# A change to a kernel

A Trainium2 kernel in Tile. Each change is traced through the code before it is run; then its result is given, and at the end why.

## The inputs

From the reference program:

~~~python
D_MODEL = 1024
BATCH = 1
SEQ = 1024
DEPTH = 1
CHUNK = 64
D_MIX = D_MODEL
HEAD_DIM = 64
GROUP_W = D_MIX // 4
A_GROUPS = GROUP_W // HEAD_DIM
A_BLOCK = 128
B_HEADS = GROUP_W // HEAD_DIM
B_PREV_CHUNKS = 8
B_BAND = (B_PREV_CHUNKS + 1) * CHUNK
REL_CLIP = 128
C_HEADS = GROUP_W // HEAD_DIM
IDX_HEADS = 8
IDX_DIM = 64
TOPK_MAX = 256
Q_BLOCK = 128
T5_BUCKETS = 32
T5_MAX_DIST = 128
N_MEM = 256
M_HEADS = GROUP_W // HEAD_DIM
DEEPNORM_ALPHA = (2 * DEPTH) ** 0.25
DEEPNORM_BETA = (8 * DEPTH) ** -0.25
LN_EPS = 1e-5
SPLITS = (GROUP_W, GROUP_W, GROUP_W,
          GROUP_W, GROUP_W, GROUP_W, GROUP_W,
          GROUP_W, GROUP_W, GROUP_W, GROUP_W,
          IDX_HEADS * IDX_DIM, IDX_DIM, IDX_HEADS,
          GROUP_W, GROUP_W)
D_IN = sum(SPLITS)
kernel_name = "hybrid_streaming_gmlp_band_dsa_mem"
_first_inputs = setup_inputs
_narrow_inputs = setup_inputs
~~~

The reference program's inputs, by name, type and shape:

~~~text
x: float32 [1, 1024, 1024]
mem: float32 [1, 256, 1024]
ln_in_g: float32 [1024]
ln_in_b: float32 [1024]
w_in: float32 [1, 1024, 3912]
b_in: float32 [1, 3912]
a_ln_g: float32 [1, 256]
a_ln_b: float32 [1, 256]
a_ws: float32 [1, 4, 128, 128]
a_bs: float32 [1, 4, 128]
b_rel: float32 [1, 4, 257]
t5_table: float32 [32, 4]
w_mem_kv: float32 [1, 1024, 512]
w_out: float32 [1, 1024, 1024]
b_out: float32 [1, 1024]
ln_g: float32 [1, 1024]
ln_b: float32 [1, 1024]
~~~

## The kernel

This version passes the check below. Parts that the changes do not touch are left out, as marked.

~~~python
import math
from contextlib import ExitStack
import numpy as np
import concourse.bass as bass
import concourse.tile as tile
from concourse import mybir
from concourse.masks import make_identity
from concourse._compat import with_exitstack
F32 = mybir.dt.float32
F32R = mybir.dt.float32r
F16 = mybir.dt.float16
BF16 = mybir.dt.bfloat16
U16 = mybir.dt.uint16
F8 = mybir.dt.int8
U32 = mybir.dt.uint32
AF = mybir.ActivationFunctionType
ALU = mybir.AluOpType
AX = mybir.AxisListType
PSUM = bass.MemoryType.PSUM
DRAM = bass.MemoryType.DRAM
P = 128
NB = 8
KT = 8
SEQ = 1024
DM = 1024
EPS = 1e-5
ALPHA = 2.0 ** 0.25
NEG = -1e30
LOW = -2e38
PSHIFT = 14.0 * math.log(2.0)
TOPK = 256
C0_FIRST, LATE = (0, 1, 6, 7, 5), "17 16 15 14 04 13 03 12 02 11 10"
HR = 2
BOOST_Q = 2000
WH = (0, 0)
MHB = 2
LAG_O = 14
OB, LB = 400, 0
LG_AT = 0
PRELOAD = (6,)
FIRST_LOADS = "xgmxmwxwx"
ML_V = (6,)
HR_V = 6
LB_V = (7, 6)
HR_S4 = 3
WO_V = 0
LAG, LAG_T, LAG_S, LAG_C = 22, 15, 4, 6
INDEX_ORDER, EARLY = "h0 q2 h1 q3 h2 h3", "a0 a1 m0 m1"
B0_ORDER, B1_ORDER, C0_PROJ = "g0 v1 g1 k0 k1", "q0 q1 k0 k1 v0 g0 v1 g1", "k0 k1 q0 q1 v0 g0 v1 g1"
RATES = (48, 64, 64, 64)
PRI = 10 ** 6
PACE = ((10,), (8,), (9,), (10,), (15,))
MASKS = (6, 7, 5), (4, 3, 2)
C1_STEPS = 40
C1_ORDER, C1_HELD, HELD_PARTS, HELD_STEPS = "k0 k1 v1 q1 v0 g1", "q0 g0", 5, 16
OUT_FROM, OUT_PER = 3, 1
S4, EV, WB, SB, BOOST = 8, 4, 5, 4, 400
TB = 4
INDEX_GROUPS = (2, 3), (4,), (5,), (6,), (7,)
BANKS = {"pp": 2, "qk": 2, "pt": 3, "pv": 1}
A_U, A_V, A_G, B_Q, B_K, B_V, B_G = 0, 256, 512, 768, 1024, 1280, 1536
C_Q, C_K, C_V, C_G, I_Q, I_K, I_W, M_Q, M_G = 1792, 2048, 2304, 2560, 2816, 3328, 3392, 3400, 3656
def f32(ap):
    return ap.bitcast(F32)
@with_exitstack
def tile_trunk(ctx, tc, x, mem, ln_in_g, ln_in_b, w_in, b_in, a_ln_g, a_ln_b, a_ws, a_bs,
               b_rel_rev, t5_table, w_mem, w_out, b_out, ln_g, ln_b, bucket1h, out):
    nc = tc.nc
    G, SP = nc.gpsimd, nc.sync
    class Engine:
        def __init__(self, engine):
            self.engine, self.after, self.last = engine, None, None
        def __getattr__(self, name):
            op = getattr(self.engine, name)
            def run(*a, **k):
                ins = op(*a, **k)
                self.last = ins.ins
                if self.after is not None:
                    tc.add_manual_dep(ins.ins, self.after.name, mybir.DependencyInfo(
                        mybir.DependencyClass.NoSync, mybir.DependencyReason.DATA), reason="filler")
                return ins
            return run
    PE, V, S = Engine(nc.tensor), Engine(nc.vector), Engine(nc.scalar)
    def run(steps):
        while True:
            try:
                next(steps)
            except StopIteration as e:
                return e.value
    cp = ctx.enter_context(tc.tile_pool(name="cp", bufs=1))
    gp = ctx.enter_context(tc.tile_pool(name="gp", bufs=1))
    ps = ctx.enter_context(tc.tile_pool(name="ps", bufs=1, space=PSUM))
    dp = ctx.enter_context(tc.tile_pool(name="dp", bufs=1, space=DRAM))
    ident = cp.tile([P, P], F32, name="ident")
    make_identity(nc, ident)
    mhalf = cp.tile([P, 1], F32, name="mhalf")
    V.memset(mhalf, -0.5)
    shift1 = cp.tile([P, 1], F32, name="shift1")
    V.memset(shift1, PSHIFT)
    one = cp.tile([P, 1], BF16, name="one")
    S.activation(one, mhalf, AF.Copy, scale=-2.0)
    def bcast(t, vec):
        n = vec.shape[-1]
        SP.dma_start(out=t, in_=bass.AP(tensor=vec.tensor, offset=vec.offset, ap=[[0, P], [1, n]]))
    def rstd_of(var, tmp):
        G.tensor_scalar(tmp, var, EPS, 0.0, ALU.add, ALU.add)
        G.tensor_tensor(tmp, tmp, mhalf, ALU.pow)
    col = {}
    bias = cp.tile([P, 31], F32, name="bias")
    hbias = cp.tile([P, 31], F32, name="hbias")
    spans = ((0, 26, P), (I_K, 1, 72), (M_Q, 4, P))
    for c0, n, _ in spans:
        for t in range(n):
            col[c0 + t * P] = len(col)
    def load_biases():
        V.memset(hbias, 0.0)
        for c0, n, m in spans:
            a = col[c0]
            SP.dma_start(out=bias[:m, a:a + n], in_=b_in[c0:c0 + n * m].rearrange("(t p) -> p t", p=m))
            V.tensor_scalar(hbias[:m, a:a + n], bias[:m, a:a + n], 0.5, None, ALU.mult)
    h_dram = [dp.tile([P, DM], F32, name=f"h_dram{r}") for r in range(NB)]
    gate_dram = [[dp.tile([P, 512], F32, name=f"gate{k}_{i}") for i in range(2)] for k in range(KT)]
    mix_dram = [dp.tile([P, KT, P], F32, name=f"mix{r}") for r in range(NB)]
    rows_dram = {g: dp.tile([4, 384], F32, name=f"rows_dram{g}") for g in "BC"}
    near_dram = {g: dp.tile([P, 4, 384], F32, name=f"near_dram{g}") for g in "BC"}
    hT = [[gp.tile([P, KT, 512], F32R, tag="big", bufs=4, name=f"hT{part}{i}") for part in "hl"] for i in range(2)]
    def hh(k, a, b):
        return hT[a // 512][0][:, k, a % 512:a % 512 + b - a]
    def hl(k, a, b):
        return hT[a // 512][1][:, k, a % 512:a % 512 + b - a]
    def s4(name, dt=F32R, shape=(P, SEQ)):
        return gp.tile(list(shape), dt, tag="s4", bufs=S4, name=name)
    def small(shape, name, bufs=3):
        return gp.tile(list(shape), F32, tag=name, bufs=bufs, name=name)
    def lane(base):
        was = tc.cur_priority
        tc.cur_priority = base
        return was
    ep = ctx.enter_context(ExitStack())
    E = ep.enter_context(tc.tile_pool(name="ep", bufs=1))
    def ev(name, bufs=EV):
        return E.tile([P, 512], F32, tag="ev", bufs=bufs, name=name)
    def bank(tag, name=None):
        return ps.tile([P, 512], F32, tag=tag, bufs=BANKS[tag], name=name or tag)
    loads = []
    def wblock(w, c0, m=P):
        raw = E.tile([P, KT, P], F32, tag="raw", bufs=2, name="raw")
        loads.append(SP.dma_start(out=raw[:, :, :m], in_=w[:, c0:c0 + m].rearrange("(k p) c -> p k c", p=P)).ins)
        ts = []
        if m < P:
            narrow = [gp.tile([P, 2, KT // 2, m], F32R, tag=tag, bufs=1, name="wnar") for tag in ("planes", "score6")]
        for q in range(2):
            t = E.tile([P, 2, 4, P], F32R, tag="w", bufs=WB, name="wblk") if m == P else narrow[q]
            r = raw[:, 4 * q:4 * q + 4, :m]
            if WH[0] <= len(loads) < WH[1]:
                G.tensor_scalar(t[:, 0], r, 1.0, 0.0, ALU.mult, ALU.add)
            else:
                S.activation(t[:, 0], r, AF.Copy)
            G.tensor_sub(t[:, 1], r, f32(t[:, 0]))
            ts.append(t)
        return ts
    def project(t, a, b, m=P, hi=hh, lo=hl, tag="pp"):
        acc = bank(tag, "acc")
        for k in range(KT):
            wh, wl = t[k // 4][:, 0, k % 4, :m], t[k // 4][:, 1, k % 4, :m]
            PE.matmul(acc[:m, :b - a], wh, hi(k, a, b), start=(k == 0), stop=False)
            PE.matmul(acc[:m, :b - a], wh, lo(k, a, b), start=False, stop=False)
            PE.matmul(acc[:m, :b - a], wl, hi(k, a, b), start=False, stop=(k == KT - 1))
            yield
        return acc
    HALVES = ((0, 512), (512, 1024))
    def silu_of(acc, bcol):
        hb = hbias[:, bcol:bcol + 1]
        xh, t = ev("xh"), ev("t")
        S.activation(xh, acc, AF.Identity, bias=hb, scale=0.5)
        S.activation(t, acc, AF.Tanh, bias=hb, scale=0.5)
        V.scalar_tensor_tensor(t, t, 1.0, xh, ALU.add, ALU.mult)
        return t
    def gelu_of(acc, bcol):
        xh, t = ev("xh"), ev("t")
        S.activation(xh, acc, AF.Identity, bias=hbias[:, bcol:bcol + 1], scale=0.5)
        S.activation(t, xh, AF.Square)
        G.tensor_scalar(t, t, 4 * 0.044715, 1.0, ALU.mult, ALU.add)
        G.tensor_mul(t, t, xh)
        S.activation(t, t, AF.Tanh, scale=2.0 * math.sqrt(2.0 / math.pi))
        V.scalar_tensor_tensor(t, t, 1.0, xh, ALU.add, ALU.mult)
        return t
    def v_parts(vT, dst, nblk, tag="pp"):
        pt = bank(tag, "vt")
        for j in range(nblk):
            PE.transpose(pt[:, j * P:(j + 1) * P], vT[:, j * P:(j + 1) * P], ident)
        src = pt[:, :nblk * P].rearrange("p (r h d) -> p r h d", r=nblk, h=2)
        res = ev("vr")
        rest = res[:, :nblk * P].rearrange("p (r h d) -> p r h d", r=nblk, h=2)
        S.activation(dst[:, :, :, 0, :], src, AF.Copy)
        V.tensor_sub(rest, src, dst[:, :, :, 0, :])
        S.activation(dst[:, :, :, 1, :], rest, AF.Copy)
        G.tensor_sub(dst[:, :, :, 2, :], rest, dst[:, :, :, 1, :])
    def two_heads(q, k, pieces):
        last = None
        for accs, c, n, qs, ks in pieces:
            for t, (x, y) in enumerate(((q[0], k[0]), (q[1], k[0]), (q[0], k[1]))):
                for odd in range(2):
                    rows = slice(64 * odd, 64 * odd + 64)
                    ins = PE.matmul(accs[odd][:, c:c + n], x[rows, qs:qs + P], y[rows, ks:ks + n],
                                    start=(t == 0), stop=(t == 2))
                    if last is not None:
                        tc.add_manual_dep(ins.ins, last.name, mybir.DependencyInfo(
                            mybir.DependencyClass.NoSync, mybir.DependencyReason.DATA), reason="in turn")
                    last = ins.ins
    def two_banks():
        return bank("qk"), bank("pt", "qk")
    def pieces_of(n):
        return {640: ((0, 384), (384, 640)), 768: ((0, 384), (384, 768)), 896: ((0, 384), (384, 896)),
                1024: ((0, 512), (512, 1024))}.get(n, ((0, n),))
    g_in = s4("g_in", F32)
    b_col = cp.tile([P, KT], F32, name="b_col")
    mT = [s4(f"mT{i}", F32R, (P, 4, 256)) for i in range(4)]
    def x_load(rb):
        tag = ("S", "S", "S", "S", "s4", "score7", "v3", "v3")[rb]
        xt = gp.tile([P, DM], F32, tag=tag, bufs={"S": SB, "v3": 2, "s4": S4}.get(tag, 1), name="xt")
        SP.dma_start(out=xt, in_=x[rb * P:(rb + 1) * P, :])
        return xt
    def x_rows(rb, xt):
        st = E.tile([P, 2, 6], F32, tag="st", bufs=2, name="st")
        V.bn_stats(st[:, 0], xt[:, :512])
        V.bn_stats(st[:, 1], xt[:, 512:])
        mv = E.tile([P, 2], F32, tag="mv", bufs=2, name="mv")
        V.bn_aggr(mv, st)
        rs = E.tile([P, 1], F32, tag="rs", bufs=2, name="rs")
        with tc.high_priority(offset=BOOST):
            rstd_of(mv[:, 1:2], rs)
        V.scalar_tensor_tensor(xt, xt, mv[:, 0:1], g_in, ALU.subtract, ALU.mult)
        with tc.high_priority(offset=BOOST):
            S.activation(xt, xt, AF.Copy, scale=rs)
    def x_parts(half, xts):
        high, rest = hT[half]
        for k in range(KT):
            pt = bank(("pt", "qk")[k % 2], "xT")
            for j in range(4):
                PE.transpose(pt[:, j * P:(j + 1) * P], xts[j][:, k * P:(k + 1) * P], ident)
            begin = S.activation(high[:, k, :], pt, AF.Identity, bias=b_col[:, k:k + 1])
            end = V.scalar_tensor_tensor(rest[:, k, :], pt, b_col[:, k:k + 1], f32(high[:, k, :]), ALU.add, ALU.subtract)
        return end.ins, begin.ins
    def mem_load(r):
        mt = s4("mt", F32)
        SP.dma_start(out=mt, in_=mem[r * P:(r + 1) * P, :])
        return mt
    def mem_parts(r, mt):
        for q in range(2):
            pt = bank("pt")
            for j in range(4):
                k = 4 * q + j
                PE.transpose(pt[:, j * P:(j + 1) * P], mt[:, k * P:(k + 1) * P], ident)
            src, dst = pt.rearrange("p (a b) -> p a b", a=4), slice(r * P, (r + 1) * P)
            S.activation(mT[q][:, :, dst], src, AF.Copy)
            V.tensor_sub(mT[2 + q][:, :, dst], src, f32(mT[q][:, :, dst]))
    def mhi(k, a, b):
        return mT[k // 4][:, k % 4, a:b]
    def mlo(k, a, b):
        return mT[2 + k // 4][:, k % 4, a:b]
    def gate_half(t, c0, kt, i, tag="pp"):
        acc = yield from project(t, *HALVES[i], tag=tag)
        with tc.high_priority(offset=BOOST):
            g = silu_of(acc, col[c0])
        SP.dma_start(out=gate_dram[kt][i], in_=g)
    def parts_half(t, c0, parts, a, b, boost=BOOST):
        hi, lo = parts
        acc = yield from project(t, a, b)
        n, bc = b - a, bias[:, col[c0]:col[c0] + 1]
        with tc.high_priority(offset=boost):
            S.activation(hi[:, a:b], acc[:, :n], AF.Identity, bias=bc)
            V.scalar_tensor_tensor(lo[:, a:b], acc[:, :n], bc, f32(hi[:, a:b]), ALU.add, ALU.subtract)
    farB = cp.tile([P, 384], BF16, name="farB")
    V.memset(farB, 0.0)
    V.memset(farB[64:128, 0:64], NEG)
    xts, mts, w_kv = [], [], []
    for what in FIRST_LOADS:
        if what == "x":
            xts.append(x_load(len(xts)))
        if what == "m":
            mts.append(mem_load(len(mts)))
        if what == "w":
            w_kv.append(wblock(w_mem, len(w_kv) * P))
        if what == "g":
            bcast(g_in, ln_in_g)
    SP.dma_start(out=b_col, in_=ln_in_b.rearrange("(t p) -> p t", p=P))
    load_biases()
    for r in range(2):
        mem_parts(r, mts[r])
    for rb in range(4):
        x_rows(rb, xts[rb])
    def kv_of_mem(i):
        t = ev("kv")
        for pair in range(2):
            acc = run(project(w_kv[2 * i + pair], 0, 256, P, mhi, mlo))
            S.activation(t[:, pair * 256:pair * 256 + 256], acc[:, :256], AF.Copy)
            if not i:
                w_kv.append(wblock(w_mem, 256 + pair * P))
        return t
    km = kv_of_mem(0)
    first_half = x_parts(0, xts)
    vm = kv_of_mem(1)
    wik = wblock(w_in, I_K, 72)
    wmg = wblock(w_in, M_G)
    ikh = s4("ikh")
    ikl = s4("ikl")
    iwT = s4("iwT", F32)
    def ik_half(a, b):
        acc = run(project(wik, a, b, 72))
        bk = col[I_K]
        with tc.high_priority(offset=BOOST):
            for lo in (0, 64):
                S.activation(ikh[lo:lo + 64, a:b], acc[0:64, :], AF.Identity, bias=bias[0:64, bk:bk + 1])
            S.activation(iwT[64:72, a:b], acc[64:72, :], AF.Identity, bias=bias[64:72, bk:bk + 1])
            for lo in (0, 64):
                V.scalar_tensor_tensor(ikl[lo:lo + 64, a:b], acc[0:64, :], bias[0:64, bk:bk + 1],
                                       f32(ikh[0:64, a:b]), ALU.add, ALU.subtract)
    with tc.issue_after(loads[3]):
        xts += [x_load(rb) for rb in range(4, NB)]
    ik_half(0, 512)
    with tc.issue_after(first_half[0]):
        for rb in range(4, NB):
            x_rows(rb, xts[rb])
    run(gate_half(wmg, M_G, 6, 0, "pv"))
    second_half = x_parts(1, xts[4:])
    v3m_t = s4("v3m", BF16, (P, 2048))
    v3m = [v3m_t[:, 768 * i:768 * i + 768].rearrange("p (r h t d) -> p r h t d", r=2, h=2, t=3) for i in range(2)]
    for pair in range(2):
        v_parts(vm[:, pair * 256:pair * 256 + 256], v3m[pair], 2)
    ik_half(512, 1024)
    run(gate_half(wmg, M_G, 6, 1, "pv"))
    iw = cp.tile([P, NB, 8], F32, name="iw")
    km_t = s4("km", F32R, (P, 2, 2, 256))
    kmem = [(km_t[:, 0, i, :], km_t[:, 1, i, :]) for i in range(2)]
    with tc.issue_after(second_half[0]), tc.issue_after(second_half[1]):
        S.activation(km_t[:, 0], km.rearrange("p (i n) -> p i n", i=2), AF.Copy)
        V.tensor_sub(km_t[:, 1], km.rearrange("p (i n) -> p i n", i=2), f32(km_t[:, 0]))
    def near_table(g, t):
        SP.dma_start(out=rows_dram[g], in_=t)
        SP.dma_start(out=near_dram[g], in_=rows_dram[g].unsqueeze(0).to_broadcast([P, 4, 384]))
    def table_loads():
        rev, oh = ev("rev")[:4, :257], ev("oh")[:32, :384]
        tab = E.tile([32, 4], F32, name="tab")
        SP.dma_start(out=rev, in_=b_rel_rev)
        SP.dma_start(out=oh, in_=bucket1h)
        SP.dma_start(out=tab, in_=t5_table)
        return rev, oh, tab
    def tables(rev, oh, tab):
        nbt = ev("nbt")[:4, :384]
        V.memset(nbt, 0.0)
        V.tensor_scalar(nbt[:, 127:383], rev[:, 0:256], rev[:, 0:1], 8.0, ALU.subtract, ALU.mult)
        near_table("B", nbt)
        ptc = bank("pv", "oh")
        PE.matmul(ptc[:4, :384], tab, oh, start=True, stop=True)
        nct = ev("nct")[:4, :384]
        V.tensor_copy(nct, ptc[:4, :384])
        near_table("C", nct)
    RBS = list(range(2, NB))
    score = {rb: gp.tile([P, (rb + 1) * P], F32, name=f"score{rb}", tag=f"score{rb}") for rb in RBS}
    def iq_tile(j):
        t = wblock(w_in, I_Q + j * P)
        q = [s4("iqh"), s4("iql")]
        for a, b in ((256, 512), (512, 1024)):
            run(parts_half(t, I_Q + j * P, q, a, b, BOOST_Q))
        return q
    def index_heads(j, q):
        for rbs in INDEX_GROUPS:
            rs = {rb: [gp.tile([P, 1024], F32, tag="S", bufs=SB, name="relu") for _ in range(2)] for rb in rbs}
            pieces = [(rb, a, b, two_banks()) for rb in rbs for a, b in pieces_of((rb + 1) * P)]
            two_heads(q, (ikh, ikl), [(accs, 0, b - a, rb * P, a) for rb, a, b, accs in pieces])
            for rb, a, b, accs in pieces:
                for odd in range(2):
                    S.activation(rs[rb][odd][:, a:b], accs[odd][:, :b - a], AF.Relu, scale=0.125)
            for rb in rbs:
                n = (rb + 1) * P
                for odd in range(2):
                    h = 2 * j + odd
                    r = rs[rb][odd]
                    if h == 0:
                        V.tensor_scalar(score[rb], r[:, :n], iw[:, rb, h:h + 1], None, ALU.mult)
                    else:
                        V.scalar_tensor_tensor(score[rb], r[:, :n], iw[:, rb, h:h + 1], score[rb], ALU.mult, ALU.add)
    def gelu_half(t, c0, i):
        acc = yield from project(t, *HALVES[i])
        with tc.high_priority(offset=BOOST):
            return gelu_of(acc, col[c0])
    def gate_of_a(p):
        wu, wg = wblock(w_in, A_U + p * P), wblock(w_in, A_G + p * P)
        for i in range(2):
            u = yield from gelu_half(wu, A_U + p * P, i)
            acc = yield from project(wg, *HALVES[i], tag="pv")
            with tc.high_priority(offset=BOOST):
                g = silu_of(acc, col[A_G + p * P])
                G.tensor_mul(u, u, g)
            SP.dma_start(out=gate_dram[p][i], in_=u)
    table_parts = table_loads()
    iqs = [iq_tile(0)]
    with tc.issue_after(loads[-1]):
        for rb in range(NB):
            SP.dma_start(out=h_dram[rb], in_=xts[rb])
    tables(*table_parts)
    iqs.append(iq_tile(1))
    ptw = bank("pv", "iwt")
    for rb in range(NB):
        PE.transpose(ptw[:, rb * 8:rb * 8 + 8], iwT[64:72, rb * P:(rb + 1) * P], ident[64:72, 64:72])
    S.activation(iw, ptw[:, :64].rearrange("p (a b) -> p a b", a=NB), AF.Copy, scale=8.0 ** -0.5)
    wg7 = []
    def gates_of(order):
        for what, j in order.split():
            if what == "a":
                yield from gate_of_a(int(j))
            if what == "m":
                wg7.append(wg7[0] if wg7 else wblock(w_in, M_G + P))
                yield from gate_half(wg7[0], M_G + P, 7, int(j))
    for what, j in INDEX_ORDER.split():
        j = int(j)
        if what == "q":
            iqs.append(iq_tile(j))
        if what == "h":
            index_heads(j, iqs[j])
        run(gates_of(f"{what}{j}"))
        if what == "h" and j == 3:
            for rb in RBS:
                V.memset(score[rb][0:64, (rb + 1) * P - 64:(rb + 1) * P], LOW)
    def spread(pt, n):
        t = gp.tile([P, 10, P], F16, tag="pT", bufs=TB, name="pT")
        ph, pl = [t[:, a:a + 4].rearrange("p j q -> p (j q)") for a in (0, 4)]
        S.activation(ph[:, :n], pt[:, :n], AF.Copy)
        V.tensor_sub(pl[:, :n], pt[:, :n], ph[:, :n])
        return [ph[:, j * P:(j + 1) * P] for j in range(n // P)], [pl[:, j * P:(j + 1) * P] for j in range(n // P)]
    def turned(sc, n):
        row, nb = sc.bitcast(F16), n // P
        both = 4 * n <= 2048
        high, rest = row[:, 2 * n:3 * n], row[:, 3 * n:4 * n] if both else row[:, :n]
        G.tensor_scalar(high, sc[:, :n], 1.0, 0.0, ALU.mult, ALU.add)
        G.tensor_sub(rest, sc[:, :n], high)
        t = gp.tile([P, 10, P], F16, tag="pT", bufs=TB, name="pT")
        if both:
            SP.dma_start_transpose(out=t[:, :2 * nb, :], in_=row[:, 2 * n:4 * n])
        else:
            SP.dma_start_transpose(out=t[:, :nb, :], in_=high)
            SP.dma_start_transpose(out=t[:, nb:2 * nb, :], in_=rest)
        return [t[:, j] for j in range(nb)], [t[:, nb + j] for j in range(nb)]
    def pv_mm(pv, j, ph, pl, v3, first, last):
        PE.matmul(pv[:, j * 192:j * 192 + 192], ph, v3.rearrange("p t d -> p (t d)"),
                  start=first, stop=False)
        PE.matmul(pv[:, j * 192:j * 192 + 128], pl, v3[:, 0:2].rearrange("p t d -> p (t d)"),
                  start=False, stop=last)
    done = []
    def normalized(pv, rsum, kt):
        ri = small([P, 2], "ri")
        V.reciprocal(ri, rsum)
        o = small([P, 2, 64], "o", 2)
        done.append(V.tensor_reduce(o, pv[:, :384].rearrange("p (h t d) -> p h d t", h=2, t=3), AX.X, ALU.add).ins)
        for odd in range(2):
            S.activation(o[:, odd], o[:, odd], AF.Copy, scale=ri[:, odd:odd + 1])
        return o
    def gated(o, gate, dst):
        pt = bank("pt")
        PE.transpose(pt[:, :P], o.rearrange("p h d -> p (h d)"), ident)
        V.tensor_mul(dst, pt[:, :P], gate)
    def gate_of(kt, rb):
        t = gp.tile([P, P], F32, tag="gate", bufs=2, name="gate")
        SP.dma_start(out=t, in_=gate_dram[kt][rb // 4][:, (rb % 4) * P:(rb % 4 + 1) * P])
        return t
    def store_mix(kt, rb, t):
        SP.dma_start(out=mix_dram[rb][:, kt, :], in_=t)
    class Item:
        def __init__(self, scores, turn, values, close=None):
            self.scores, self.turn, self.values, self.close = scores, turn, values, close
    def parts_of(items):
        n = len(items)
        parts = []
        for t in range(n + 3):
            now, prev, prev2, prev3 = [items[t - d] if 0 <= t - d < n else None for d in range(4)]
            if now:
                parts.append(now.scores)
            if prev2:
                parts.append(prev2.values[-1])
            if prev:
                parts.append(prev.turn[0])
            if prev3 and prev3.close:
                parts.append(prev3.close)
            if prev:
                for turn, values in zip(prev.turn[1:], prev.values):
                    parts += [turn, values]
        return parts
    def parts_behind(items, d):
        n = len(items)
        parts = []
        for t in range(n + d + 1):
            now, then, past = [items[t - e] if 0 <= t - e < n else None for e in (0, d, d + 1)]
            if now:
                parts.append(now.scores)
            if then:
                parts.append(then.values[0])
            if past:
                parts.append(past.close)
            if then:
                parts += then.values[1:]
        return parts
    marks = []
    class Filler:
        def __init__(self, steps, engines, lag, priority=None):
            self.steps, self.engines, self.lag, self.owed, self.left = steps, engines, lag, 0.0, True
            self.priority = priority
        def take(self, n):
            self.owed += n
            while self.left and self.owed >= 1:
                self.owed -= 1
                if len(marks) >= self.lag:
                    for e in self.engines:
                        e.after = marks[-self.lag][e]
                if self.priority is not None:
                    was = lane(self.priority)
                self.left = next(self.steps, run) is not run
                if self.priority is not None:
                    self.priority = lane(was)
                for e in self.engines:
                    e.after = None
        def finish(self):
            while self.left:
                self.take(1)
    def mark():
        marks.append({e: e.last for e in (PE, V, S)})
    def weave(parts, steps=None, n=0, pacing=(), lag=LAG):
        fillers = [(Filler(steps, (PE,), lag), n)] if steps else []
        for part in parts:
            part()
            mark()
            for f, n in (*fillers, *pacing):
                f.take(n / len(parts))
        for f, _ in fillers:
            f.finish()
    def mix_of_m(pair, rbs, q):
        d = {}
        def scores():
            accs = two_banks()
            two_heads(q, kmem[pair], [(accs, 256 * r, 256, rb * P, 0) for r, rb in enumerate(rbs)])
            nb = small([P, 2, 2], "nb2")
            for odd in range(2):
                V.tensor_reduce(nb[:, odd], accs[odd].rearrange("p (r n) -> p r n", r=2), AX.X, ALU.max)
            S.activation(nb, nb, AF.Identity, bias=shift1, scale=-0.125)
            for r in range(2):
                d["rsum", r] = small([P, 2], "rsum", 5)
                sc = gp.tile([P, 1024], F32, tag="S", bufs=SB, name="sc")
                for odd in range(2):
                    S.activation(sc[:, odd * 256:odd * 256 + 256], accs[odd][:, 256 * r:256 * r + 256], AF.Exp,
                                 bias=nb[:, odd, r:r + 1], scale=0.125, accum_out=d["rsum", r][:, odd:odd + 1])
                d["p", r] = turned(sc, 512)
        def values(r):
            ph, pl = d["p", r]
            pv = bank(("pv", "pt")[r], "pv")
            for odd in range(2):
                for i in range(2):
                    pv_mm(pv, odd, ph[2 * odd + i], pl[2 * odd + i], v3m[pair][:, i, odd], i == 0, i == 1)
            d["o", r] = normalized(pv, d["rsum", r], 6)
        def close():
            for r, rb in enumerate(rbs):
                t = small([P, P], "mix", 2)
                gated(d["o", r], gate_of(6 + pair, rb), t)
                store_mix(6 + pair, rb, t)
        return Item(scores, [], [lambda: values(0), lambda: values(1)], close)
    def mix_of(kt, rb, kb0, st, near, far_of, last):
# ... lines 566 to 572 left out
        def scores():
            d["rsum"] = small([P, 2], "rsum", 5)
            d["sc"] = [gp.tile([P, 1024], F32, tag="S", bufs=SB, name="sc") for _ in range(2)]
# ... lines 576 to 578 left out
            pieces = [(a, b) for a, b in pieces_of(n)]
            for group in [pieces] if by_dma else [[piece] for piece in pieces]:
                banks = [two_banks() if by_dma else (bank("qk"), bank("qk")) for _ in group]
                two_heads(q, k, [(accs, 0, b - a, rb * P, kb0 * P + a) for accs, (a, b) in zip(banks, group)])
                for (a, b), accs, odd in [(*x, odd) for x in zip(group, banks) for odd in range(2)]:
                    for lo, hi in ((a, min(b, nfar)), (max(a, nfar), b)):
                        if lo >= hi:
                            continue
                        other = far_of(lo, hi) if hi <= nfar else nr[odd][:, 256 - n + lo:256 - n + hi]
                        i = nmx[odd]
                        V.tensor_tensor_reduce(d["sc"][odd][:, lo:hi], accs[odd][:, lo - a:hi - a], other, 0.125,
                                               mx[:, odd, i - 1:i] if i else -3e38, ALU.add, ALU.max, mx[:, odd, i:i + 1])
                        nmx[odd] += 1
            nb = small([P, 2], "nb")
# ... lines 593 to 598 left out
        def turn(odd, c):
            sc = d["sc"][odd]
            m = min(4, nk - c)
            pt = bank("pt")
            for j in range(m):
                PE.transpose(pt[:, j * P:(j + 1) * P], sc[:, (c + j) * P:(c + j + 1) * P], ident)
            d["p", odd, c] = spread(pt, m * P)
        def values(odd, c):
            if not odd and not c:
                d["pv"] = bank(("pv", "pt")[rb % 2 and by_dma], "pv")
            ph, pl = [part[c:] for part in d["p", odd]] if by_dma else d["p", odd, c]
            for j in range(min(4, nk - c)):
                pv_mm(d["pv"], odd, ph[j], pl[j], v3[:, kb0 + c + j, odd], c + j == 0, c + j == nk - 1)
            if odd and c == chunks[-1]:
                d["o"] = normalized(d["pv"], d["rsum"], kt)
        def close():
            last(lambda dst: gated(d["o"], gate_of(kt, rb), dst))
        steps = [(odd, c) for odd in range(2) for c in chunks]
        return [Item(scores, [] if by_dma else [lambda s=s: turn(*s) for s in steps], [lambda s=s: values(*s) for s in steps], close)]
    def queries_of_m(pair, q):
        wmq = wblock(w_in, M_Q + pair * P)
        q += [s4("mqh"), s4("mql")]
        for a, b in HALVES:
            yield from parts_half(wmq, M_Q + pair * P, q, a, b)
    def attention_of_m(pair, q):
        return parts_behind([mix_of_m(pair, (rb, rb + 1), q) for rb in range(0, NB, 2)], 1)
# ... lines 625 to 631 left out
    V.memset(wsn[0:64, :, 64:128], 0.0)
    pta = bank("pv", "wst")
    for g in range(4):
        PE.transpose(pta[:, g * P:(g + 1) * P], wsn[:, g, :], ident)
# ... lines 636 to 641 left out
    def a_norm(nat, vt):
        st = E.tile([P, 6], F32, tag="st", bufs=2, name="st")
        V.bn_stats(st, nat)
        mv = E.tile([P, 2], F32, tag="mv", bufs=2, name="mv")
        V.bn_aggr(mv, st)
        rs = E.tile([P, 1], F32, tag="rs", bufs=2, name="rs")
        rstd_of(mv[:, 1:2], rs)
        V.scalar_tensor_tensor(vt, nat, mv[:, 0:1], alg, ALU.subtract, ALU.mult)
        V.scalar_tensor_tensor(vt, vt, rs, alb, ALU.mult, ALU.add)
    def a_rows(ga):
        nat = s4("nat", F32)
        for r2 in range(2):
            pt = bank("pt", "avt")
            for r in range(2):
                for p in range(2):
                    c = (2 * r2 + r) * P
                    PE.transpose(pt[:, r * 256 + p * P:r * 256 + p * P + P], ga[p][:, c:c + P], ident)
            S.activation(nat[:, r2 * 512:r2 * 512 + 512], pt, AF.Copy)
        return nat
    gates_a = {}
    def a_norms(nat, r2):
        vts = gp.tile([P, 2, 256], F32, tag="vt", bufs=1, name="vt")
        for r in range(2):
            a_norm(nat[:, (2 * r2 + r) * 256:(2 * r2 + r + 1) * 256], vts[:, r])
        return vts
    def a_mix(vts, i, r2):
        if i not in gates_a:
            gates_a[i] = [gp.tile([P, 512], F32, tag="near", bufs=2, name="gate_a") for _ in range(2)]
# ... lines 670 to 683 left out
    def near_bias(g, pair):
        t = gp.tile([P, 2, 256], F32, tag="near", bufs=2, name=f"near{g}")
        d = near_dram[g]
        SP.dma_start(out=t, in_=bass.AP(tensor=d.tensor, offset=d.offset + 768 * pair + P - 1,
                                        ap=[[4 * 384 - 1, P], [384, 2], [1, 256]]))
        G.memset(t[0:64, :, 192:256], NEG)
        return t
    class Pair:
        def __init__(self, cq, ck, cv, cg, kt, pair, bank="pt"):
            self.c = [c + pair * P for c in (cq, ck, cv, cg)]
            self.kt, self.bank = kt + pair, bank
            self.w, self.turned = {}, []
        def weight(self, what):
            if what not in self.w:
                self.w[what] = wblock(w_in, self.c["qkvg".index(what)])
            return self.w[what]
        def piece(self, what, half):
            w, c = self.weight(what), self.c["qkvg".index(what)]
            if what == "q":
                if not hasattr(self, "q"):
                    self.q = [s4("qh"), s4("ql")]
                yield from parts_half(w, c, self.q, *HALVES[half])
            if what == "k":
                if not hasattr(self, "k"):
                    self.k = [s4("kh"), s4("kl")]
                yield from parts_half(w, c, self.k, *HALVES[half])
            if what == "g":
                yield from gate_half(w, c, self.kt, half)
            self.turn()
            if what == "v":
                if not hasattr(self, "v3"):
                    self.v3 = gp.tile([P, NB, 2, 3, 64], BF16, tag="v3", bufs=2, name="v3")
                acc = yield from project(w, *HALVES[half])
                with tc.high_priority(offset=BOOST):
                    vT = ev("vT")
                    S.activation(vT, acc, AF.Identity, bias=bias[:, col[c]:col[c] + 1])
                self.turned.append((vT, half))
        def turn(self):
            while self.turned:
                vT, half = self.turned.pop()
                v_parts(vT, self.v3[:, 4 * half:4 * half + 4], 4, self.bank)
        def all(self, order="q0 q1 v0 g0 v1 g1 k0 k1"):
            order = order.split()
            for i, (what, half) in enumerate(order):
                steps = self.piece(what, int(half))
                yield next(steps)
                if order[i + 1:] and order[i + 1][0] == "g":
                    self.weight("g")
                yield from steps
            self.turn()
        def stacks(self):
            return self.q, self.k, self.v3
    B = [Pair(B_Q, B_K, B_V, B_G, 2, p) for p in range(2)]
    C = [Pair(C_Q, C_K, C_V, C_G, 4, p, ("pt", "pp")[p]) for p in range(2)]
    mq = [[], []]
    ga = {}
    def gating_of_a(i, p):
        if not p:
            ga[i] = [None, None, [wblock(w_in, A_V), wblock(w_in, A_V + P)]]
        ga[i][p] = yield from gelu_half(ga[i][2][p], A_V + p * P, i)
    def first_filler():
        yield from gating_of_a(0, 0)
        yield from gating_of_a(0, 1)
        yield from queries_of_m(1, mq[1])
        nat = a_rows(ga[0])
        vts = a_norms(nat, 0)
        yield from gating_of_a(1, 0)
        steps = gating_of_a(1, 1)
        yield from some(steps, KT // 2)
        a_mix(vts, 0, 0)
        late.append(a_norms(nat, 1))
        yield from steps
    def some(steps, n):
        for _ in range(n):
            yield next(steps)
# ... lines 759 to 777 left out
    def junk():
        return gp.tile([P, 1024], BF16, tag="jk", bufs=1, name="jk")
    NR = len(RBS)
    NV = 3
    cnt = cp.tile([P, NR], F32, name="cnt")
    sgn = cp.tile([P, NR], F32, name="sgn")
    need = cp.tile([P, NR], F32, name="need")
    nn = cp.tile([P, NR], F32, name="nn")
    n511 = cp.tile([P, NR], F32, name="n511")
    nkey = cp.tile([P, NR], F32, name="nkey")
# ... lines 788 to 792 left out
    def search():
        thr = cp.tile([P, NR], U32, name="thr")
        cand = cp.tile([P, NR], U32, name="cand")
        bit = cp.tile([P, NR], U32, name="bit")
        c = cp.tile([P, NR], F32, name="c")
        v, s = slice(0, NV), slice(NV, NR)
        hi = cp.tile([P, NV], U32, name="hi")
        lo = cp.tile([P, NV], F32, name="lo")
        plane, low = [], []
        c0 = 0
        for i in range(NV):
            n = (RBS[i] + 1) * P
            plane.append(planes[:, c0:c0 + n])
            c0 += n
            V.tensor_copy(plane[-1], score[RBS[i]].bitcast(BF16).rearrange("p (n t) -> p n t", t=2)[:, :, 1])
            low.append(score[RBS[i]].bitcast(U16).rearrange("p (n t) -> p n t", t=2)[:, :, 0])
        V.memset(thr, 0)
        V.tensor_scalar(thr[:, s], thr[:, s], 1 << 31, None, ALU.bitwise_or)
        def counts_s():
            for i in range(NV, NR):
                n = (RBS[i] + 1) * P
                S.activation(E.tile([P, 1024], F8, tag="jka", bufs=1, name="jka")[:, :n], score[RBS[i]], AF.Sign,
                             bias=f32(cand[:, i:i + 1]), accum_out=c[:, i:i + 1])
        def settle(b):
            V.tensor_tensor(bit, c, bar, ALU.is_ge)
            V.scalar_tensor_tensor(thr, bit, b, thr, ALU.logical_shift_left, ALU.bitwise_or)
# ... lines 819 to 863 left out
    planes = gp.tile([P, max(2048, sum((rb + 1) * P for rb in RBS[:NV]))], BF16, tag="planes", bufs=1, name="planes")
# ... lines 865 to 871 left out
    bar = cp.tile([P, NR], F32, name="bar")
# ... lines 873 to 875 left out
        S.activation(score[rb], score[rb], AF.Copy, scale=sgn[:, i:i + 1])
    vth = cp.tile([P, NR], F32, name="vth")
    left = cp.tile([P, NR], F32, name="left")
# ... lines 879 to 897 left out
    def search_and_masks():
        yield from search()
        yield from masks(MASKS[0])
    topk = [Filler(search_and_masks(), (V, S), LAG_S, PRI)]
    def pace(i):
        return [(f, n) for f, n in zip(topk, PACE[i])]
    def early_steps():
        yield from gates_of(EARLY)
        yield from queries_of_m(0, mq[0])
    steps = early_steps()
    count = 2 * KT + sum({"a": 4, "m": 1}[what] * KT for what, _ in EARLY.split())
    weave([lambda: next(steps)] * count, None, 0, pace(0))
    run(steps)
    weave(attention_of_m(0, mq[0]), first_filler(), RATES[0], pace(1), LAG_T)
    weave(attention_of_m(1, mq[1]), second_filler(), RATES[1], pace(2), LAG_T)
    nearB = [near_bias("B", pair) for pair in range(2)]
    def mixes_of_b(pair):
        items = []
        for rb in range(NB):
            kb0 = max(0, rb - 4)
            nfar = max(0, (rb + 1 - kb0) * P - 256)
            def last(write, rb=rb):
                t = small([P, P], "mix", 2)
                write(t)
                store_mix(2 + pair, rb, t)
            items += mix_of(2 + pair, rb, kb0, B[pair].stacks(), lambda odd: nearB[pair][:, odd, :],
                            lambda lo, hi, nfar=nfar: farB[:, 384 - nfar + lo:384 - nfar + hi], last)
        return items
# ... lines 926 to 930 left out
    def mixes_of_c(pair, rb, last):
        n = (rb + 1) * P
        def near(odd):
            if rb < 2:
                return nearC[pair][:, odd, :]
            t = gp.tile([P, 256], F32, tag="comb", bufs=2, name="comb")
            G.tensor_add(t, score[rb][:, n - 256:n], nearC[pair][:, odd, :])
            return t
        return mix_of(4 + pair, rb, 0, C[pair].stacks(), near, lambda lo, hi: score[rb][:, lo:hi], last)
    stored, opened = set(), {}
    def mixes_of_c0(rb):
        def last(write):
            if rb in opened:
                opened[rb](4, write)
            else:
                t = small([P, P], "mix", 2)
                write(t)
                store_mix(4, rb, t)
            stored.add(rb)
        return mixes_of_c(0, rb, last)
# ... lines 951 to 954 left out
    L = None
    def mixes_of_c1(rb):
        d = {}
        def convert(a, b, src, eng):
            mh, ml = d["m"]
            S.activation(mh[:, a:b, :], src, AF.Copy)
            eng.tensor_sub(ml(a, b), src, f32(mh[:, a:b, :]))
        def load():
            opened[rb] = column
            if L:
                mh = L.tile([P, KT, P], F32R, tag="mh", bufs=MHB, name="mh")
                low = L.tile([P, KT, P], F32R, tag="ml", bufs=MHB, name="ml")
                raw = L.tile([P, KT, P], F32, tag="mixt", bufs=2, name="mixt")
                lows, raws = [[t[:, 0:4, :], t[:, 4:8, :]] for t in (low, raw)]
            else:
                mh = gp.tile([P, KT, P], F32R, tag="planes", bufs=1, name="mh")
                lows = [gp.tile([P, 4, P], F32R, tag=tag, bufs=1, name="ml") for tag in ("jk", "vt")]
                raws = [ev("mixt").rearrange("p (k c) -> p k c", k=4) for _ in range(2)]
            def ml(a, b):
                return lows[a // 4][:, a % 4:a % 4 + b - a, :]
            d["m"] = mh, ml
            for a, b in ((0, 4), (4, 5), (6, 8)) if rb in stored else ((0, 4), (6, 8)):
                src = raws[a // 4][:, a % 4:a % 4 + b - a, :]
                SP.dma_start(out=src, in_=mix_dram[rb][:, a:b, :])
                with tc.high_priority(offset=LB):
                    convert(a, b, src, V if rb in ML_V else G)
            ready.append((rb, mh, ml))
        def column(k, write):
            t = small([P, P], "mix", 2)
            write(t)
            with tc.high_priority(offset=OB):
                convert(k, k + 1, t.unsqueeze(1), V)
        def last(write):
            column(5, write)
            closed.add(rb)
        items = mixes_of_c(1, rb, last)
        first = items[0].scores
        def start():
            if rb not in opened and (L or not opened):
                load()
            first()
# ... lines 996 to 999 left out
    def hr_load(rb):
        hr = L.tile([P, DM], F32, tag="hr", bufs=HR, name="hr") if rb > HR_S4 else s4("hr", F32)
        SP.dma_start(out=hr, in_=h_dram[rb])
        return hr
    def project_out(rb, mh, ml):
        hr = hr_load(rb) if rb < NB - 1 else hr7
        if rb > HR_V:
            with tc.high_priority(offset=OB):
                V.scalar_tensor_tensor(hr, hr, ALPHA, bo, ALU.mult, ALU.add)
        else:
            G.tensor_scalar(hr, hr, ALPHA, 0.0, ALU.mult, ALU.add)
            G.tensor_add(hr, hr, bo)
        pieces = 2 if rb else 4
        width = DM // pieces
        st = L.tile([P, 4, 6], F32, tag="st", bufs=2, name="st")
        accs = []
        def step(i, k):
            c = slice(i * width, (i + 1) * width)
            acc = accs[c.start // 512][:, c.start % 512:c.start % 512 + width]
            wh, wl = [t[:, k % 4, c] for t in wo[k // 4]]
            PE.matmul(acc, mh[:, k, :], wh, start=(k == 0), stop=False)
            PE.matmul(acc, mh[:, k, :], wl, start=False, stop=False)
            PE.matmul(acc, ml(k, k + 1)[:, 0, :], wh, start=False, stop=(k == 5))
            if k == 5:
                with tc.high_priority(offset=OB):
                    V.tensor_add(hr[:, c], acc, hr[:, c])
                V.bn_stats(st[:, i], hr[:, c])
        left = [[5, 4, 7, 6, 3, 2, 1, 0] for _ in range(pieces)]
        while any(left):
            for i, ks in enumerate(left):
                if ks and (ks[-1] not in (4, 5) or rb in (stored, closed)[ks[-1] - 4]):
                    if i * width // 512 == len(accs):
                        accs.append(bank("pp", "acc"))
                    step(i, ks.pop())
                    break
            yield True
        mv = L.tile([P, 2], F32, tag="mv", bufs=2, name="mv")
        V.bn_aggr(mv, st[:, :pieces])
        rs = L.tile([P, 1], F32, tag="rs", bufs=2, name="rs")
# ... lines 1039 to 1041 left out
        if rb:
# ... lines 1043 to 1045 left out
            for c, lb in zip(halves, lbs):
                if rb > 1:
                    (V if rb in LB_V else G).tensor_add(hr[:, c], hr[:, c], lb)
                else:
                    V.scalar_tensor_tensor(hr[:, c], hr[:, c], rs, lb, ALU.mult, ALU.add)
            SP.dma_start(out=out[rows, :], in_=hr)
        else:
            for c, lb in zip(halves, lbs):
                V.scalar_tensor_tensor(hr[:, c], hr[:, c], mv[:, 0:1], lg[:, c], ALU.subtract, ALU.mult)
                V.scalar_tensor_tensor(hr[:, c], hr[:, c], rs, lb, ALU.mult, ALU.add)
                SP.dma_start(out=out[rows, c], in_=hr[:, c])
    def out_filler():
        while True:
            if ready:
                yield from project_out(*ready.pop(0))
            yield None
    items = []
    for what in LATE.split():
        items += (mixes_of_c0, mixes_of_c1)[int(what[0])](int(what[1]))
    parts = parts_of(items)
    wo = [[gp.tile([P, 4, DM], F32R, tag="big", bufs=4, name=f"wo{part}{i}") for part in "hl"] for i in range(2)]
    for k in range(KT):
        hi, lo = [t[:, k % 4, :] for t in wo[k // 4]]
        raw = E.tile([P, DM], F32, tag="raw", bufs=2, name="rawo")
        SP.dma_start(out=raw, in_=w_out[k * P:(k + 1) * P, :])
        for half in range(2):
            c = slice(half * 512, half * 512 + 512)
            S.activation(hi[:, c], raw[:, c], AF.Copy)
            (V if k % 2 < half * WO_V else G).tensor_sub(lo[:, c], raw[:, c], f32(hi[:, c]))
    weave_part = parts[:HELD_PARTS]
    held = C[1].all(C1_HELD)
    weave(weave_part, held, HELD_STEPS)
    ep.close()
    L = ctx.enter_context(tc.tile_pool(name="lp", bufs=1, reuse_waits="tile"))
# ... lines 1080 to 1082 left out
    bo = L.tile([P, DM], F32, name="bo")
    bcast(bo, b_out)
    shift = L.tile([P, DM], F32, tag="hr", bufs=HR, name="shift")
    bcast(shift, ln_in_b)
    with tc.high_priority(offset=OB):
        V.scalar_tensor_tensor(bo, shift, ALPHA, bo, ALU.mult, ALU.add)
    rest = parts[HELD_PARTS:]
    steps = out_filler()
    weave_rest = Filler(steps, (PE,), LAG_O)
    for i, part in enumerate(rest):
        part()
        if i == LG_AT:
            lg = gp.tile([P, DM], F32, tag="planes", bufs=1, name="lg")
            bcast(lg, ln_g)
            lbs = [gp.tile([P, 512], F32, tag=tag, bufs=1, name="lb") for tag in ("jk", "vt")]
# ... lines 1098 to 1104 left out
_SHAPES = ["x", "mem", "ln_in_g", "ln_in_b", "w_in", "b_in", "a_ln_g", "a_ln_b", "a_ws", "a_bs",
           "b_rel_rev", "t5_table", "w_mem_kv", "w_out", "b_out", "ln_g", "ln_b", "bucket1h"]
def _bucket_one_hot():
    m = np.zeros((32, 384), np.float32)
    for t in range(383):
        rel = t - 255
        n = abs(rel)
        b = n if n < 8 else 7 + sum(n >= e for e in (8, 12, 16, 23, 32, 46, 64, 91))
        m[b + (16 if rel > 0 else 0), t] += 8.0
        m[15, t] -= 8.0
    return m
def kernel(**inputs):
# ... lines 1117 to 1123 left out
    for name in _SHAPES:
        v = a[name]
        while v.ndim > 1 and v.shape[0] == 1:
            v = v[0]
        v = np.ascontiguousarray(v)
        arrays["in_" + name] = v
        args.append(nc.dram_tensor("in_" + name, v.shape, mybir.dt.from_np(v.dtype), kind="ExternalInput").ap())
    o = nc.dram_tensor("out", (SEQ, DM), F32, kind="ExternalOutput").ap()
# ... lines 1132 to 1136 left out
~~~

## The check

Each version is built for the chip and then run in the instruction-level simulator with its race detector on. The run must end, and the outputs must be finite and agree with the reference within bounds. A version can fail by a data race, a semaphore race, a deadlock, NaN or inf, wrong values, a read of memory that it has not written, or a refusal by the build. The simulator fills memory that was never written with NaN and refuses most reads of bytes that still belong to an earlier tile. Tile gives a tile its slot at its first write; tiles of one tag take their slots in the order in which the code first writes them, while other ready work may be reordered; a deadlock over slots is found when the kernel is built. The race detector takes semaphore waits and drains, with what follows from them, as order. Queue order serves between TensorE's matmuls and transposes, except in the row-tile case below; on another engine it does not order a compute instruction's write after an earlier compute instruction's read, whatever the distance. It also counts as data races, when nothing orders them, two engines on one PSUM bank and 32-partition quadrant, reads included; two matmuls from different row tiles of one tiling mode into one bank and quadrant; and two Pool instructions in which different Q7 cores both read or both write the same 16 partitions, the cores being counted from each operand's start partition. A wait on an engine's compute instruction covers its earlier compute instructions. Most reads of SBUF or PSUM bytes last written under another tensor's name are refused, padding included.

## Change 1, to the kernel above

~~~diff
--- before.py
+++ after.py
@@ -264,9 +264,9 @@
         with tc.high_priority(offset=BOOST):
             g = silu_of(acc, col[c0])
         SP.dma_start(out=gate_dram[kt][i], in_=g)
-    def parts_half(t, c0, parts, a, b, boost=BOOST):
+    def parts_half(t, c0, parts, a, b, boost=BOOST, tag="pp"):
         hi, lo = parts
-        acc = yield from project(t, a, b)
+        acc = yield from project(t, a, b, tag=tag)
         n, bc = b - a, bias[:, col[c0]:col[c0] + 1]
         with tc.high_priority(offset=boost):
             S.activation(hi[:, a:b], acc[:, :n], AF.Identity, bias=bc)
@@ -362,7 +362,7 @@
         t = wblock(w_in, I_Q + j * P)
         q = [s4("iqh"), s4("iql")]
         for a, b in ((256, 512), (512, 1024)):
-            run(parts_half(t, I_Q + j * P, q, a, b, BOOST_Q))
+            run(parts_half(t, I_Q + j * P, q, a, b, BOOST_Q, "pv" if b > 512 and j > 1 else "pp"))
         return q
     def index_heads(j, q):
         for rbs in INDEX_GROUPS:
~~~

### Trace

1. Hunk 1: `parts_half` gains a seventh parameter, `tag="pp"`, and forwards it to `project`, which opens `bank(tag, "acc")`. Hunk 2: `iq_tile` passes `"pv" if b > 512 and j > 1 else "pp"`. The accumulators touched are those of the (512, 1024) half for j = 2 and 3, which move from PSUM tag "pp" (2 slots) to "pv" (1 slot). No pool, shape, SBUF tile or DMA is altered.

2. Arguments: the call is `parts_half(t, I_Q + j * P, q, a, b, BOOST_Q, "pv" ...)` against `(t, c0, parts, a, b, boost, tag)`. The string lands on `tag`, and `boost` is still BOOST_Q = 2000. The other callers, `queries_of_m` and `Pair.piece`, pass five arguments and stay on "pp". For (256, 512), b = 512 is not above 512, so it uses "pp". For (512, 1024), j = 0 and 1 use "pp", while j = 2 and 3 use "pv".

3. Size and legality: `bank` makes `[P, 512]` F32, 2048 bytes per partition, one bank. The matmul writes `acc[:128, :512]`, which fills it. BANKS still totals 2 + 2 + 3 + 1 = 8 banks. The Trainium skill's PSUM page limits one matmul output to one bank, which holds. ScalarE and VectorE read it, and the VectorE instruction has `acc` as its only PSUM tensor, since `hi` and `lo` are in SBUF.

4. Accumulation: does any older content leak into the reused bank? Trip k = 0 starts with `start=(k == 0)`, trip k = 4 adds three products, and trip k = 7 ends with `stop=(k == KT - 1)`. The skill's PSUM page says the first matmul's flag clears the bits of the whole bank over the quadrants written; M = 128 covers all four. All 512 columns are then overwritten, so the old contents of `ptw` cannot be added.

5. Order of "pv" tiles in the code: two `gate_half(wmg, ..., "pv")`, then `ptc` in `tables`, then `ptw`, then q2's half, q3's half, and afterwards the `project(wg, ..., tag="pv")` of EARLY's a0. `ptw` has eight transposes of `iwT` and one reader, `S.activation(iw, ptw[:, :64]...)`. The q2 accumulator can take the slot only once that reader is done. That reader needs only `iwT`, so nothing in h0 or q2 stands before it.

6. Could q2's hold on "pv" close a cycle with the s4 slots? S4 = 8. After `iwT` is freed by `ptw`'s transposes, the residents are ikh, ikl, v3m, km, plus iqh/iql for j = 0 and j = 1: eight. Hence q2's `hi[:, 256:512]` waits for iq0's last readers, the h0 matmuls. Those matmuls use `bank("qk")` and `bank("pt", "qk")`, drained by Relu into "S" tiles, which VectorE folds into `score` using `iw`. None of them opens "pv" or "pp". So q2's accumulators, one in "pp" and one in "pv", may sit waiting while h0 finishes; no edge goes back.

7. Middle trip, q3: its "pv" tile needs q2's Identity and its `scalar_tensor_tensor` finished. Those need q2's s4 slots, freed by h0. q3's own s4 slots need iq1 freed by h1, which in code follows q2. h1 reads iq1, ikh and ikl, and takes only qk and pt banks. h2 then reads q2's parts and h3 reads q3's. The chain runs h0, q2, q3 and h1, q3 evacuation, h2, h3, forward only.

8. The other end: `gates_of("h0")` and the like match neither "a" nor "m", so no "pv" tile appears inside the loop from them. a0's first "pv" tile waits for q3's evacuation, which depends on h1 only. The EARLY weave binds the top-k filler's V and S instructions after marks of earlier parts; `search` needs the scores, and q3 needs nothing from `search`. Some of `search` and `masks` is left out, but they follow q3 in either tag choice.

9. "pp" side: the removed tiles leave q2's first half, q3's first half, then a0's gelu accumulators. With two slots, fewer tiles now wait. The "w" ring (5 slots) is freed when q2's and q3's matmuls complete; these wait on "pv" only as in steps 5 and 7. Does a weight tile needed by an earlier "pv" tenant wait for q2's? `wmg` was loaded long before q2, and `ptc` and `ptw` use no "w" tile.

10. Collisions: two engines on the "pv" bank would be TensorE against ScalarE or VectorE, or ScalarE against VectorE. The hi activation writes what VectorE reads through `f32(hi[:, a:b])`, which orders those two readers. The next tenant's matmuls wait for both through the tile release. Both operands span 128 rows, so row tiles do not split.

11. Values: `hi` and `lo` receive columns 512 to 1023 from the same products in the same order, with the same bias. Columns 0 to 255 remain unwritten, and `two_heads` reads `qs = rb * P` from 256 up.

12. Weighing: the riskiest access is q2's first matmul into the single "pv" bank behind `ptw`; `S.activation(iw, ptw[:, :64]...)` frees it independently of any index work. The slot chain of steps 6 to 8 is acyclic. The forecast is a pass, with a small remainder for scheduling in left-out lines.

Verdict before the run: it passes the check (chance of passing: 94 in 100).

### Result

The version passed the check. It also gave the right result on a Trainium2 chip.

## Why change 1 passed

A near version deadlocked:

~~~text
DeadlockException: Deadlock detected!
Tile gate_2558 (needed by I-2559, InstDMACopy from kernel.py::465) is waiting for a slot of tag 'gate' (without tag= or offset=, a tile's tag is its name) of pool 'gp' (bufs=2); all of that tag's slots are held by gate_2411, gate_2418.
Tile iql_784 (needed by I-811, InstTensorScalarPtr from kernel.py::76) is waiting for a slot of tag 's4' of pool 'gp' (bufs=8); all of that tag's slots are held by ikh_430, ikl_431, iqh_700, iqh_783, iql_701, iwT_432, km_677, v3m_598.
Tile iwt_839 (needed by I-840, InstMatmult from kernel.py::76) is waiting for a slot of tag 'pv' of pool 'ps' (bufs=1); all of that tag's slots are held by acc_812.
[cut]
~~~

From that version to this one:

~~~diff
--- before.py
+++ after.py
@@ -363,5 +363,5 @@
         q = [s4("iqh"), s4("iql")]
         for a, b in ((256, 512), (512, 1024)):
-            run(parts_half(t, I_Q + j * P, q, a, b, BOOST_Q, "pv" if b > 512 else "pp"))
+            run(parts_half(t, I_Q + j * P, q, a, b, BOOST_Q, "pv" if b > 512 and j > 1 else "pp"))
         return q
     def index_heads(j, q):
~~~

The tight place is the end of `iq_tile(1)`. It comes just before `ptw = bank("pv", "iwt")`, whose transposes are the last readers of `iwT`. Tag "s4" has eight slots. The message lists them as held by ikh, ikl, both j = 0 tiles, iqh_783, iwT, km and v3m. The j = 0 tiles stay held until h0's matmuls are done, and h0 cannot finish without `iw`, which comes from `ptw`, so `iql` of j = 1 must take the slot that `iwT` gives up.

In the near version the (512, 1024) accumulator of j = 1 sat in "pv", which has one slot. The message gives two edges: iql_784 waits for an s4 slot, and iwt_839 waits for "pv", held by acc_812. The code supplies the rest. acc_812, likely that accumulator, is released only after its `V.scalar_tensor_tensor(lo[:, a:b], ...)`, which writes `iql`. `iwT` is released only after `PE.transpose(ptw[...], iwT[64:72, ...])`. The ring closes. The waiting `gate` tile is likely a consequence.

`j > 1` keeps j = 1 on "pp", so "pv" is free for `ptw` and `iwT` is released. For j = 2 and 3 the accumulator follows `ptw`, and its s4 slots come from the h0 and h1 matmuls, which use only "qk" and "pt" banks. The rule, that a tile waits until its tag's slot is released, comes from the message and the code.

The trace in hindsight. The forecast was right. Steps 5 and 6 decided it: `ptw` stands before q2, its reader needs only `iwT`, and after `iwT` the eight s4 residents leave q2 waiting on h0, which opens no "pv" bank. The count of eight agrees with the message's list once iql of j = 1 takes `iwT`'s slot. Step 8 is false in "which depends on h1 only": q3's evacuation also needs q2's, through the single "pv" slot, and hence h0, as step 7 says. Step 5's order leaves out a tenant: `pta = bank("pv", "wst")` stands in the code between q3's half and a0's `project(wg, ..., tag="pv")`, so a0's first "pv" tile follows `pta`, and `pta` is the tile that follows q3's. The chain stays acyclic. Step 8 also touched left-out parts of `search` and `masks`; the pass settles that no deadlock arises there. The chip run gave the right result.

To carry over. When an accumulator moves to a one-slot PSUM tag, check whether its evacuation writes a tile whose SBUF slot is freed only by a later tenant of that same PSUM tag, and test each loop trip separately.
